# A change to a kernel

A Trainium2 kernel in raw Bass. Each change is traced through the code before it is run; then its result is given, and at the end why.

## The inputs

From the reference program:

~~~python
D_MODEL = 1024
BATCH = 1
SEQ = 512
DEPTH = 1
CONV_WIDTH = D_MODEL
CONV_TAPS = 3
POOL_WIDTH = D_MODEL
POOL_WINDOWS = (2, 4, 8, 16)
N_POOL_GROUPS = len(POOL_WINDOWS)
POOL_GROUP = POOL_WIDTH // N_POOL_GROUPS
N_BRANCHES = 2
IN_COLS = 3 * CONV_WIDTH + POOL_WIDTH + N_BRANCHES * D_MODEL
PEER_HEADS = 8
N_KEYS = 128
N_EXPERTS = N_KEYS * N_KEYS
PEER_TOPK = 16
QUERY_DIM = 256
HALF_QUERY = QUERY_DIM // 2
TOKEN_CHUNK = 128
EPS = 1e-6
kernel_name = "hybrid_shortconv_pool_peer_block"
_drawn_inputs = setup_inputs
def setup_inputs(seed: int = 0) -> dict:
    key = jax.random.key(seed)
    ks = jax.random.split(key, 18)
    f32 = jnp.float32
    L, D = DEPTH, D_MODEL
    nrm = lambda k, shape, sc: (jax.random.normal(k, shape, f32) * sc)
    return {
        "x": jax.random.normal(ks[0], (BATCH, SEQ, D), f32),
        "norm_mix_g": 1.0 + nrm(ks[1], (L, D), 0.02),
        "w_in": nrm(ks[2], (L, D, IN_COLS), D ** -0.5),
        "conv_w": nrm(ks[3], (L, CONV_TAPS, CONV_WIDTH), CONV_TAPS ** -0.5),
        "w_conv_out": nrm(ks[4], (L, CONV_WIDTH, D), CONV_WIDTH ** -0.5),
        "pool_w": nrm(ks[5], (L, N_POOL_GROUPS, POOL_GROUP, POOL_GROUP), POOL_GROUP ** -0.5),
        "pool_scale": 1.0 + nrm(ks[6], (L, POOL_WIDTH), 0.02),
        "w_pool_out": nrm(ks[7], (L, POOL_WIDTH, D), POOL_WIDTH ** -0.5),
        "w_out": nrm(ks[8], (L, D, D), D ** -0.5),
        "norm_ffn_g": 1.0 + nrm(ks[9], (L, D), 0.02),
        "w_query": nrm(ks[10], (L, D, PEER_HEADS * QUERY_DIM), D ** -0.5),
        "sub_keys": nrm(ks[11], (L, PEER_HEADS, 2, N_KEYS, HALF_QUERY), HALF_QUERY ** -0.5),
        "expert_u": nrm(ks[12], (L, N_EXPERTS, D), D ** -0.5),
        "expert_v": nrm(ks[13], (L, N_EXPERTS, D), 0.5),
        "norm_final_g": 1.0 + nrm(ks[14], (D,), 0.02),
    }
def setup_inputs(seed=0):
    import zlib
    import numpy as np
    out = dict(_drawn_inputs(seed))
    spreads = {}
    factors = {}
    for name, (base, spread) in spreads.items():
        noise = np.random.default_rng([zlib.crc32(name.encode()), seed]).standard_normal(out[name].shape)
        drawn = base * np.exp(spread * noise) if base else spread * noise
        out[name] = __import__('jax').numpy.asarray(drawn.astype(out[name].dtype))
    for name, factor in factors.items():
        out[name] = (out[name] * factor).astype(out[name].dtype)
    return out
~~~

## The kernel

This version passes the check below. Parts that the changes do not touch are left out, as marked.

~~~python
from contextlib import ExitStack
import numpy as np
import concourse.bass as bass
import concourse.mybir as mybir
F32, F32R, U32 = mybir.dt.float32, mybir.dt.float32r, mybir.dt.uint32
BF16 = mybir.dt.bfloat16
ALU, ACT, AX = mybir.AluOpType, mybir.ActivationFunctionType, mybir.AxisListType
P = 128
T = 512
D = 1024
NB = D // P
TAPS = 3
WINDOWS = (2, 4, 8, 16)
PAD = max(WINDOWS)
HEADS = 8
TOPK = 16
KEYS = 128
HALVES = 2 * HEADS
CHUNKS = T // P
EPS = 1e-6
X_PARTS = 4
RAW_GROUPS = 2
WARM_PRODUCTS = 24
HALF = D // 2
SLOTS = 4
LOWEST = -3.4028234663852886e38
N_IN, N_POOL = 4 * NB, len(WINDOWS)
AT_POOL = N_IN
AT_GATE = AT_POOL + N_POOL
AT_OUT = AT_GATE + 4 * NB
AT_QUERY = AT_OUT + NB
AT_U = AT_QUERY + HALVES
AT_V = AT_U + KEYS
N_TILES = AT_V + KEYS
GT = P
DT = T - GT
DENSE = slice(GT, T)
PAIRS = HEADS * TOPK
ROW_SLOTS = 4
TOP_A, LOW_B = 4, 4
WIDE = TOP_A * TOPK
CANDS = WIDE + (TOPK - TOP_A) * LOW_B
PAIRS_OF_HEADS = HEADS // 2
TOPK_STEPS = CHUNKS * PAIRS_OF_HEADS - 4
ONEHOT_AT = TOPK_STEPS + 3
ROUND = 2
TOKENS_PER_ROUND = 64
ROUNDS = DT // TOKENS_PER_ROUND
PLAIN_AT = ONEHOT_AT + ROUND * ROUNDS
U_STEPS = KEYS // SLOTS
TOKENS_PER_GROUP = 4
GROUPS_PER_ROUND = TOKENS_PER_ROUND // TOKENS_PER_GROUP
MASKED = 16
MASKS_PER_ROUND = TOKENS_PER_ROUND // MASKED
GATE_PARTS = 3
DOTS_TOPK = 3
DOTS_BEFORE = (1, 1, 1, 1, 1, 1, 1, 2, 1, 1, 1, 1)
DOTS_ROUND = (1, 1, 1, 1, 1, 1, 1, 2)
DOTS_PLAIN = (2, 2, 1, 2)
ROWS_V = (DOTS_TOPK * (TOPK_STEPS // 2 - 1) + sum(DOTS_BEFORE) + ROUNDS * sum(DOTS_ROUND)
          + (U_STEPS - 1 - PLAIN_AT) * sum(DOTS_PLAIN))
KEPT_STEPS = 5
assert U_STEPS - KEPT_STEPS >= PLAIN_AT and KEPT_STEPS == 5
PIECE = 32
N_PIECES = DT // PIECE
BLOCK = 4
E2_BLOCK = BLOCK * SLOTS
G_FIRST = (2 * SLOTS - 1, SLOTS)
USES_GATE = NB
USES_OUT = USES_GATE + NB
USES_QUERY = USES_OUT + NB // SLOTS
USES_U = USES_QUERY + HALVES // SLOTS
USES_V = USES_U + U_STEPS
COL_G_MIX, COL_G_FFN, COL_G_FIN, COL_SCALE, COL_CONV = 0, 8, 16, 24, 32
COL_INV = COL_CONV + TAPS * NB
N_PARAMS = COL_INV + PAD
def g_spans(block):
    first = SLOTS * (BLOCK * block - KEPT_STEPS)
    if first >= 0:
        return ((first, first + E2_BLOCK),)
    if first + E2_BLOCK <= 0:
        return ((first + KEYS, first + KEYS + E2_BLOCK),)
    return ((first + KEYS, KEYS), (0, first + E2_BLOCK))
def g_pieces(block, m):
    first = G_FIRST[min(block, 2) - 1]
    tiles = E2_BLOCK - first
    done = lambda n: -(-N_PIECES * n // tiles) if n > 0 else 0
    return range(done(m - first), done(m - first + 1))
def ds(i, n=1):
    return bass.ds(i, n)
class MemoryMap:
    def __init__(self, nc, at):
        self.nc, self.at = nc, at
    def __call__(self, name, shape, dtype=F32):
        size = (2 if dtype == BF16 else 4) * int(np.prod(shape[1:]))
        tensor = self.nc.alloc_sbuf_tensor_at(name, shape, dtype, offset=self.at)
        self.at += (size + 31) // 32 * 32
        return tensor
class Chain:
    def __init__(self, engine, sem):
        self.engine, self.sem, self.count, self.base = engine, sem, 0, 0
    def enter(self, i, per_pass):
        self.start, self.per_pass, self.count = self.base + self.count, per_pass, 0
        self.base = i * per_pass + self.start
    def leave(self, passes):
        assert self.count == self.per_pass, (self.count, self.per_pass)
        self.base, self.count = self.start + passes * self.per_pass, 0
    def did(self, instruction):
        instruction.then_inc(self.sem, 1)
        self.count += 1
    def wait(self):
        self.engine.wait_ge(self.sem, self.base + self.count)
    def hold(self, carrier):
        self.wait()
        self.engine.sem_inc(carrier, 1)
def build(nc, x_t, params_d, w_in_d, pool_d, gate_d, w_out_d, query_d, keys_d, u_d, v_d, u_rows, out_d,
          act_dram, g_dram):
    ctx = ExitStack()
    with ctx:
        fixed = MemoryMap(nc, (nc.sbuf_base + 31) // 32 * 32)
        h_t = fixed("h_t", [P, NB, T])
# ... lines 122 to 129 left out
        row_stat = fixed("row_stat", [P, T])
        stat = fixed("stat", [P, 5, CHUNKS])
        warm = fixed("warm", [P, 3])
        ones = fixed("ones", [P, P])
# ... lines 134 to 136 left out
        params = fixed("params", [P, N_PARAMS])
# ... lines 138 to 203 left out
        g_in = [region(f"g_in{k}", [P, N_PIECES, E2_BLOCK, PIECE])
                for k, region in enumerate((v_part, MemoryMap(nc, xn_at)))]
        a_f = v_part("a_f", [P, 2, DT])
        a_hi = v_part("a_hi", [P, SLOTS, DT], F32R)
        a_lo = v_part("a_lo", [P, SLOTS, DT], F32R)
        assert v_part.at <= peer.at
        def kept_at(k, b):
            if k == 0:
                return act_in[:, b, :]
            if k == 1:
                if b < 2:
                    return (e1, e2)[b][:].rearrange("p c h r -> p (c h r)")[:, 0:DT]
                return (gate_t, gate_rest)[b - 2][:]
            if k < KEPT_STEPS - 1:
                return kept[:, k - 2, b, :]
            return act_out[:, b, :]
        squares = MemoryMap(nc, xn_at)("squares", [P, NB, T])
        out_sb = MemoryMap(nc, fixed.at)("out_sb", [P, NB, T])
        bank = [ctx.enter_context(nc.psum_tensor(f"bank{b}", [P, T], F32)) for b in range(8)]
        def sem(name):
            return ctx.enter_context(nc.semaphore(name))
# ... lines 225 to 233 left out
        consts = sem("consts")
        squared = sem("squared")
        added = sem("added")
        summed = sem("summed")
        h_ready = sem("h_ready")
        xg_h, xg_l = sem("xg_h"), sem("xg_l")
# ... lines 240 to 255 left out
        masks_ready = sem("masks_ready")
        onehots_used = sem("onehots_used")
        g_copied = sem("g_copied")
        g_stored = [sem(f"g_stored{k}") for k in range(2)]
        act_loaded = [sem(f"act_loaded{b}") for b in range(SLOTS // 2)]
        g_loaded = [sem(f"g_loaded{k}") for k in range(2)]
        af_ready, ah_ready, al_ready = sem("af_ready"), sem("ah_ready"), sem("al_ready")
        acc_done = sem("acc_done")
        h2_ready, out_ready, out_stored = sem("h2_ready"), sem("out_ready"), sem("out_stored")
        x_turned, x_tok_ready = sem("x_turned"), sem("x_tok_ready")
        rows_loaded = [sem(f"rows_loaded{k}") for k in range(ROW_SLOTS)]
        wait_carried = sem("wait_carried")
        experts_ready = sem("experts_ready")
        v_rows_used = sem("v_rows_used")
        rows_used = sem("rows_used")
        dots_gelu = sem("dots_gelu")
        tok_done = sem("tok_done")
        var_ready, root_ready = sem("var_ready"), sem("root_ready")
        diag_ready = sem("diag_ready")
        spread, spread_copied = sem("spread"), sem("spread_copied")
        warmed = sem("warmed")
        held = sem("held")
        dve_step = sem("dve_step")
        block = ctx.enter_context(nc.Block())
        def load_x(engine, k):
            blocks = slice(k * NB // X_PARTS, (k + 1) * NB // X_PARTS)
            engine.dma_start(h_t[:, blocks, :], x_t[:, blocks, :]).then_inc(x_loaded[k], 16)
        @block.sync
        def _(sp):
            def load_raw(source, k, n, slot):
                if not isinstance(n, int) or n >= SLOTS:
                    sp.wait_ge(lo_done, n - SLOTS + 1)
                sp.dma_start(w_raw[:, slot, :], source[ds(k), :, :].rearrange("o p d -> (o p) d")
                             ).then_inc(raw_loaded[slot], 16)
            def load_all(source, first, count, start=0):
                with sp.Fori(start // SLOTS, count // SLOTS) as i:
                    for b in range(SLOTS):
                        load_raw(source, SLOTS * i + b, SLOTS * i + (first + b), b)
            sp.dma_start(params[:], params_d).then_inc(params_loaded, 16)
            for half, loaded in ((0, half_loaded), (1, raw_loaded[0])):
                columns = slice(half * HALF, (half + 1) * HALF)
                sp.dma_start(w_raw[:, 0, columns], w_in_d[0, :, columns]).then_inc(loaded, 16)
            load_x(sp, 2)
            for b in range(1, SLOTS):
                load_raw(w_in_d, b, b, b)
# ... lines 301 to 304 left out
            for k in range(HALVES):
                if k == 2 * SLOTS:
                    sp.wait_ge(job_done, AT_QUERY)
                    sp.dma_start(keys_t[:], keys_d).then_inc(keys_loaded, 16)
                load_raw(query_d, k, AT_QUERY + k, k % SLOTS)
            def load_g(block, piece):
                at = 0
                for begin, end in g_spans(block):
                    sp.dma_start(g_in[block % 2][:, piece, at:at + end - begin, :], g_dram[:, piece, begin:end, :]
                                 ).then_inc(g_loaded[block % 2], 16)
                    at += end - begin
            load_all(u_d, AT_U, KEYS - N_PIECES)
            for k in range(2):
                sp.wait_ge(g_stored[k], 16 * N_PIECES // 2)
            for piece in range(N_PIECES):
                e2 = KEYS - N_PIECES + piece
                load_raw(u_d, e2, AT_U + e2, e2 % SLOTS)
                load_g(0, piece)
            def load_v_group(g):
                e2 = SLOTS * (g - KEPT_STEPS) % KEYS
                for b in range(SLOTS):
                    load_raw(v_d, e2 + b, SLOTS * g + (AT_V + b), b)
                    if b % 2 == 1 and g >= KEPT_STEPS:
                        sp.wait_ge(af_ready, b + 1 if g == KEPT_STEPS else SLOTS * (g - 1) + b + 1)
                        sp.wait_ge(act_stored[b // 2], 16 * (g - KEPT_STEPS + 1))
                        sp.dma_start(act_in[:, b - 1:b + 1, :].rearrange("p b t -> p (b t)"), act_dram[(e2 + b) // 2]
                                     ).then_inc(act_loaded[b // 2], 16)
                    block, m = g // BLOCK + 1, SLOTS * (g % BLOCK) + b
                    if block < U_STEPS // BLOCK:
                        if block == 1 and m == G_FIRST[0]:
                            sp.wait_ge(job_done, AT_V)
                        elif block > 1 and m == G_FIRST[1]:
                            sp.wait_ge(af_ready, E2_BLOCK * (block - 1))
                        for piece in g_pieces(block, m):
                            load_g(block, piece)
            for g in range(U_STEPS):
                load_v_group(g)
            for j in range(NB):
                sp.wait_ge(out_ready, j + 1)
                sp.dma_start(out_d[:, j, :], out_sb[:, j, :]).then_inc(out_stored, 16)
            sp.wait_ge(out_stored, 16 * NB)
        @block.gpsimd
        def _(pool):
            pool.memset(ones[:], 1.0).then_inc(consts, 1)
            pool.memset(z_pad[:, 0:TAPS - 1], 0.0).then_inc(consts, 1)
            pool.memset(p_pad[:, 0:PAD], 0.0).then_inc(consts, 1)
            pool.memset(ident[:], 0.0).then_inc(consts, 1)
            pool.iota(iota_place[:], pattern=[[1, TOPK], [0, TOPK]], base=0, channel_multiplier=0,
                      allow_small_or_imprecise_dtypes=True).then_inc(consts, 1)
            pool.iota(iota_key[:], pattern=[[1, KEYS], [0, 2]], base=0, channel_multiplier=0,
                      allow_small_or_imprecise_dtypes=True).then_inc(consts, 1)
            pool.wait_ge(consts, 6)
            pool.affine_select(out=ident[:], in_=ident[:], compare_op=ALU.not_equal, fill=1.0, base=0,
                               pattern=[[-1, P]], channel_multiplier=1).then_inc(consts, 1)
            def gather(table, r, slot):
                pool.indirect_dma_start(out=rows[:, slot, :], out_offset=None,
                                        in_=table.rearrange("a p d -> (a p) d"),
                                        in_offset=bass.IndirectOffsetOnAxis(ap=expert[:, r:r + 1], axis=0)
                                        ).then_inc(rows_loaded[slot], 16)
            pool.wait_ge(experts_ready, 1)
            pool.wait_ge(x_turned, 2)
            for r in range(PAIRS):
                if r >= ROW_SLOTS:
                    pool.wait_ge(rows_used, r - ROW_SLOTS + 1)
                pool.sem_inc(wait_carried, 1)
                gather(u_rows, r, r % ROW_SLOTS)
            for r in range(PAIRS):
                if r < ROW_SLOTS:
                    pool.wait_ge(rows_used, PAIRS - ROW_SLOTS + r + 1)
                else:
                    pool.wait_ge(v_rows_used, r - ROW_SLOTS + 1)
                pool.sem_inc(wait_carried, 1)
                gather(v_d, r, r % ROW_SLOTS)
        @block.scalar
        def _(act):
            def load_root_table(count):
                act.activation(warm[:, count - 1:count], ones[:, 0:1], ACT.Sqrt).then_inc(warmed, 1)
            def root(count):
                act.wait_ge(var_ready, count)
                act.activation(stat[:, 1, :], stat[:, 0, :], ACT.Sqrt).then_inc(root_ready, 1)
            def split_weight(n, slot, times):
                act.wait_ge(raw_loaded[slot], 16 * times)
                if not isinstance(n, int) or n >= SLOTS:
                    act.wait_ge(job_done, n - SLOTS + 1)
                act.activation(w_hi[:, slot, :], w_raw[:, slot, :], ACT.Copy).then_inc(hi_done, 1)
            load_x(act, 0)
            load_x(act, 1)
            load_x(act, 3)
            def square_x(j):
                act.activation(squares[:, j, :], h_t[:, j, :], ACT.Square).then_inc(squared, 1)
            act.wait_ge(consts, 1)
            load_root_table(1)
            act.wait_ge(params_loaded, 16)
            for j in range(NB):
                if j % (NB // X_PARTS) == 0:
                    act.wait_ge(x_loaded[j * X_PARTS // NB], 16)
                act.activation(xg_hi[j], h_t[:, j, :], ACT.Copy,
                               scale=params[:, COL_G_MIX + j:COL_G_MIX + j + 1]).then_inc(xg_h, 1)
                if j == 0:
                    act.wait_ge(half_loaded, 16)
                    act.activation(w_hi[:, 0, 0:HALF], w_raw[:, 0, 0:HALF], ACT.Copy).then_inc(half_hi, 1)
                if j == 1:
                    act.wait_ge(raw_loaded[0], 16)
                    act.activation(w_hi[:, 0, HALF:], w_raw[:, 0, HALF:], ACT.Copy).then_inc(hi_done, 1)
                    square_x(0)
                    square_x(1)
# ... lines 411 to 415 left out
            split_weight(3, 3, 1)
            act.wait_ge(spread, 1)
            act.activation(row_stat[:], bank[5][:], ACT.Copy).then_inc(spread_copied, 1)
            def norm_block(j):
                act.wait_ge(xn_f, j + 1)
                act.activation(xn_hi[:, j, :], scratch[:, j % 2, :], ACT.Copy).then_inc(xn_h, 1)
            def pool_hi(i):
                act.wait_ge(pf_ready, i + 1)
                act.activation(mix_hi[:, ds(i), :].rearrange("p o t -> p (o t)"), pool_f[:], ACT.Copy
                               ).then_inc(ph_ready, 1)
            def u_high(i):
                act.wait_ge(uf_ready, i + 1)
                act.activation(u_hi[:, ds(i), :].rearrange("p o t -> p (o t)"), u_f[:], ACT.Copy).then_inc(uh_ready, 1)
            for i in range(RAW_GROUPS):
                split_weight(SLOTS * i + 4, 0, i + 2)
# ... lines 431 to 439 left out
            with act.Fori(RAW_GROUPS, NB) as i:
                act.wait_ge(job_done, SLOTS * i + 1)
                act.activation(p_pad[:, PAD:], bank[0][:], ACT.Copy).then_inc(p_copied, 1)
                split_weight(SLOTS * i + 4, 0, i + 2)
                act.wait_ge(job_done, SLOTS * i + 2)
                act.activation(c_sb[:], bank[1][:], ACT.Copy).then_inc(c_copied, 1)
                split_weight(SLOTS * i + 5, 1, i + 2)
                pool_hi(i)
# ... lines 448 to 450 left out
            for g in range(N_POOL):
                act.wait_ge(job_done, AT_POOL + g + 1)
                for jo in range(2):
                    j = 2 * g + jo
                    act.activation(mix_hi[:, j, :], bank[4 + 2 * (g % 2) + jo][:], ACT.Copy,
                                   scale=params[:, COL_SCALE + j:COL_SCALE + j + 1]).then_inc(mh_ready, 1)
                split_weight(AT_GATE + g, g, NB + 2)
            with act.Fori(0, NB) as i:
# ... lines 459 to 464 left out
                act.wait_ge(gf_ready, i + 1)
                act.activation(merged_hi[:, ds(i), :], scratch[:, 0, :], ACT.Copy).then_inc(gh_ready, 1)
            load_root_table(2)
            with act.Fori(0, NB // SLOTS) as i:
                for b in range(SLOTS):
                    split_weight(SLOTS * i + (AT_OUT + SLOTS + b), b, i + (2 * NB + 3))
                    act.wait_ge(h_ready, SLOTS * i + (b + 1))
                    act.activation(scratch[:, b % 2, :], h_t[:, ds(SLOTS * i + b), :], ACT.Square).then_inc(squared, 1)
                    act.activation(xn_hi[:, ds(SLOTS * i + b), :], h_t[:, ds(SLOTS * i + b), :], ACT.Copy,
                                   scale=params[:, ds(SLOTS * i + (COL_G_FFN + b))]).then_inc(xg_h, 1)
            def copy_scores(i, b):
                act.wait_ge(scored, SLOTS * i + (b + 1))
                act.activation(scores[:, :, ds(SLOTS * i + b), :].rearrange("p c o n -> p c (o n)"),
                               bank[4 + b][:].rearrange("p (c n) -> p c n", c=CHUNKS),
                               ACT.Copy).then_inc(scores_ready, 1)
            def query_tile(i, b):
                act.wait_ge(job_done, SLOTS * i + (AT_QUERY + b + 1))
                act.activation(q_sb[:, b, :], bank[b][:], ACT.Copy).then_inc(q_ready, 1)
                split_weight(SLOTS * i + (AT_QUERY + SLOTS + b), b, i + (AT_QUERY // SLOTS + 2))
                if b >= 1:
                    copy_scores(i, b - 1)
            query_tile(0, 0)
            root(2)
            query_tile(0, 1)
            act.wait_ge(spread, 2)
            act.activation(row_stat[:], bank[6][:], ACT.Copy).then_inc(spread_copied, 1)
            query_tile(0, 2)
            query_tile(0, 3)
# ... lines 493 to 499 left out
            for j in range(NB):
# ... lines 501 to 503 left out
                else:
                    act.wait_ge(job_done, AT_QUERY + HALVES)
                act.activation(xn_hi[:, j, :], xn_full[:, j, :], ACT.Copy).then_inc(xn_h, 1)
            query_tile(HALVES // SLOTS - 1, SLOTS - 1)
            copy_scores(HALVES // SLOTS - 1, SLOTS - 1)
            for k in range(2):
                act.wait_ge(x_turned, k + 1)
                act.activation(x_tok[:, k * T:(k + 1) * T], bank[4 + k][:], ACT.Copy).then_inc(x_tok_ready, 1)
            def gelu_tile(step, b):
                act.wait_ge(job_done, SLOTS * step + (AT_U + b + 1))
# ... lines 514 to 528 left out
            def copy_g(s, q):
                k, t = q // 8, TOKENS_PER_GROUP * (q % 8)
                if q % 8 == 0 and (not isinstance(s, int) or s > 0):
                    act.wait_ge(g_stored[k], 16 * s)
                act.wait_ge(onehots_used, GROUPS_PER_ROUND * s + (SLOTS + q + 1))
                act.activation(g_sb[:, k, :, t:t + TOKENS_PER_GROUP].rearrange("p e t -> p t e"),
                               bank[4 + q % SLOTS][:].rearrange("p (t e) -> p t e", e=KEYS),
                               ACT.Copy).then_inc(g_copied, 1)
            def store_g(s, k):
                act.wait_ge(g_copied, GROUPS_PER_ROUND * s + (SLOTS + 8 * (k + 1)))
                act.dma_start(g_dram[:, ds(2 * s + k), :, :].rearrange("p o e t -> p (o e) t"),
                              g_sb[:, k, :, :]).then_inc(g_stored[k], 16)
            def g_round(s):
                for b in range(ROUND * SLOTS):
                    gelu_tile(ROUND * s + (ONEHOT_AT + b // SLOTS), b % SLOTS)
                    for q in (2 * b, 2 * b + 1):
                        copy_g(s, q)
                    if b % SLOTS == SLOTS - 1:
                        store_g(s, b // SLOTS)
# ... lines 548 to 555 left out
            for c in range(CHUNKS):
                act.activation(best[:, c, :, :], best[:, c, :, :], ACT.Exp, scale=stat[:, 3, c:c + 1]
                               ).then_inc(exp_ready, 1)
            for b in range(SLOTS // 2, SLOTS):
# ... lines 560 to 562 left out
            for b in range(SLOTS // 2):
                gelu_tile(TOPK_STEPS + 2, b)
            for k, turned_to in enumerate((e1_b[:], e2_b[:], gate_t[:])):
                act.wait_ge(turned, k + 1)
                act.activation(turned_to, bank[4 + k][:, 0:DT], ACT.Copy).then_inc(turned_copied, 1)
            act.activation(gate_b[:, 0, :], bank[6][:, 0:DT], ACT.Copy).then_inc(turned_copied, 1)
            act.wait_ge(turned_copied, 4)
            act.sem_inc(g_copied, SLOTS)
# ... lines 571 to 579 left out
            def split_a(m, b):
                act.wait_ge(af_ready, m + 1)
                act.activation(a_hi[:, b, :], a_f[:, b % 2, :], ACT.Copy).then_inc(ah_ready, 1)
            for b in range(SLOTS):
                gelu_tile(U_STEPS - 1, b)
                split_a(b, b)
            def v_group(g):
                for b in range(SLOTS):
                    split_weight(SLOTS * g + (AT_V + b), b, g + (AT_V // SLOTS + 1))
                    split_a(SLOTS * g + b, b)
            gelu_dots_at = (SLOTS + PAIRS - ROWS_V) // SLOTS
            for g in range(1, gelu_dots_at + 1):
                v_group(g)
            act.wait_ge(rows_used, PAIRS)
            act.activation(dots[:], dots[:], ACT.Gelu).then_inc(dots_gelu, 1)
            with act.Fori(gelu_dots_at + 1, U_STEPS) as g:
                v_group(g)
            load_root_table(3)
            for j in range(NB):
                act.wait_ge(h2_ready, j + 1)
                act.activation(squares[:, j, :], h_t[:, j, :], ACT.Square).then_inc(squared, 1)
            root(3)
        @block.tensor
        def _(pe):
            def k_block(tensor, slot, k):
                return tensor[:, slot, k * P:(k + 1) * P]
            def tile_product(n, b, uses, act_hi, act_lo, parts=None, base=0, tokens=slice(0, T), used=None,
                             halves=False):
                if halves:
                    pe.wait_ge(half_lo, 1)
                else:
                    pe.wait_ge(lo_done, n + 1)
                pe.wait_ge(bank_free[b], uses)
                for k in range(NB):
                    if halves and k == NB // 2:
                        pe.wait_ge(lo_done, n + 1)
                    if parts is not None:
                        pe.wait_ge(parts, base + k + 1)
                    hi, lo = k_block(w_hi, b, k), k_block(w_lo, b, k)
                    out = bank[b][:, tokens]
                    x_hi, x_lo = (x[k] if isinstance(x, list) else x[:, k, tokens] for x in (act_hi, act_lo))
                    pe.matmul(out, hi, x_hi, start=k == 0, stop=False)
                    pe.matmul(out, hi, x_lo, start=False, stop=False)
                    last = pe.matmul(out, lo, x_hi, start=False, stop=k == NB - 1)
                    if used is not None and k < NB - 1:
                        last.then_inc(used, 1)
                last.then_inc(job_done, 1)
            def sum_squares(to, source, j):
                for c in range(CHUNKS):
                    last = pe.matmul(bank[to][:, c * NB + j:c * NB + j + 1], source[:, c * P:(c + 1) * P],
                                     ones[:, 0:1], start=True, stop=True)
                last.then_inc(summed, 1)
            def spread_inverse(to, count):
                pe.wait_ge(diag_ready, count)
                pe.matmul(bank[to][:], ones[:], row_stat[:], start=True, stop=True).then_inc(spread, 1)
            pe.wait_ge(consts, 1)
            for _ in range(WARM_PRODUCTS):
                pe.matmul(bank[6][:, 0:P], ones[:], ones[:], start=True, stop=True)
            for n in range(SLOTS * RAW_GROUPS):
                tile_product(n, n % SLOTS, n // SLOTS + 1, xg_hi, xg_lo, xg_l if n == 0 else None, halves=n == 0)
                if n == 1:
                    pe.wait_ge(added, 1)
                    sum_squares(4, squares[:, 0, :], 0)
                if n == 2:
                    spread_inverse(5, 1)
            with pe.Fori(RAW_GROUPS, NB) as i:
                for b in range(SLOTS):
# ... lines 647 to 661 left out
            with pe.Fori(0, NB) as i:
                for b, (a_h, a_l) in enumerate(((xn_hi, xn_lo), (xn_hi, xn_lo), (u_hi, u_lo), (mix_hi, mix_lo))):
                    if b == 2:
                        pe.wait_ge(ul_ready, NB)
# ... lines 666 to 671 left out
            def score(i, b):
                pe.wait_ge(q_ready, SLOTS * i + (b + 1))
                for c in range(CHUNKS):
                    last = pe.matmul(bank[4 + b][:, c * KEYS:(c + 1) * KEYS], q_sb[:, b, c * P:(c + 1) * P],
                                     keys_t[:, ds(SLOTS * i + b), :].rearrange("p o n -> p (o n)"),
                                     start=True, stop=True)
                last.then_inc(scored, 1)
            def query_tile(i, b, parts=None, used=None):
                tile_product(SLOTS * i + (AT_QUERY + b), b, i + (USES_QUERY + 1), xn_hi, xn_lo, parts, NB, used=used)
# ... lines 681 to 689 left out
            query_tile(0, 3)
            pe.wait_ge(spread_copied, 2)
            score(0, 2)
            score(0, 3)
# ... lines 694 to 712 left out
            def u_tile(step, b, parts=None):
                tile_product(SLOTS * step + (AT_U + b), b, step + (USES_U + 1), xn_hi, xn_lo, parts, NB, tokens=DENSE)
# ... lines 715 to 722 left out
            pe.wait_ge(gates_ready, 1)
            for k, tensor in enumerate((e1, e2, best)):
                for c in range(1, CHUNKS):
                    last = pe.transpose(bank[4 + k][:, (c - 1) * P:c * P],
# ... lines 727 to 749 left out
            def v_ready(g, b):
                pe.wait_ge(lo_done, SLOTS * g + (AT_V + b + 1))
                pe.wait_ge(al_ready, SLOTS * g + (b + 1))
            def v_block(b, j, first=False, final=False):
                hi, lo = k_block(w_hi, b, j), k_block(w_lo, b, j)
                out = bank[j][:, DENSE]
                pe.matmul(out, hi, a_hi[:, b, :], start=first, stop=False)
                pe.matmul(out, hi, a_lo[:, b, :], start=False, stop=False)
                return pe.matmul(out, lo, a_hi[:, b, :], start=False, stop=final)
            def v_tile(g, b, first=False):
                v_ready(g, b)
                for j in range(NB):
                    if first and j < SLOTS:
                        pe.wait_ge(bank_free[j], USES_V + 1)
                    last = v_block(b, j, first=first)
                last.then_inc(job_done, 1)
            pe.wait_ge(g_copied, SLOTS + DT // TOKENS_PER_GROUP)
            for b in range(SLOTS):
                v_tile(0, b, first=b == 0)
            with pe.Fori(1, U_STEPS - 1) as g:
                for b in range(SLOTS):
                    v_tile(g, b)
            for b in range(SLOTS // 2):
                v_tile(U_STEPS - 1, b)
            pe.wait_ge(tok_done, 1)
            for b in range(SLOTS // 2, SLOTS):
                v_ready(U_STEPS - 1, b)
            for j in range(NB):
                for b in range(SLOTS // 2, SLOTS):
                    v_block(b, j, final=b == SLOTS - 1)
                pe.transpose(bank[j][:, 0:GT], out_tok[:, j * P:(j + 1) * P], ident[:]).then_inc(acc_done, 1)
            for j in range(NB // 2):
                pe.wait_ge(added, 1 + j + 1)
                sum_squares(0, squares[:, 2 * j, :], j)
            spread_inverse(1, 3)
        @block.vector
        def _(dve):
            chain = Chain(dve, dve_step)
            norms = [0]
            def split_weight(n, slot):
                dve.wait_ge(hi_done, n + 1)
                dve.tensor_tensor(w_lo[:, slot, :], w_raw[:, slot, :], w_hi[:, slot, :].bitcast(F32),
                                  ALU.subtract).then_inc(lo_done, 1)
            def inverse_rms(sums, columns):
                norms[0] += 1
                var, rt, y, t, total = (stat[:, k, :] for k in range(5))
                sums = sums[:, 0:CHUNKS * NB].rearrange("p (c j) -> p c j", j=NB)[:, :, 0:columns]
                chain.did(dve.tensor_reduce(total, sums, AX.X, ALU.add))
                chain.wait()
                dve.tensor_scalar(var, total, 1.0 / D, EPS, ALU.mult, ALU.add).then_inc(var_ready, 1)
                dve.wait_ge(root_ready, norms[0])
                chain.did(dve.reciprocal(y, rt))
                chain.wait()
                chain.did(dve.tensor_tensor(t, y, y, ALU.mult))
                chain.wait()
                chain.did(dve.tensor_tensor(t, t, var, ALU.mult))
                chain.wait()
                chain.did(dve.tensor_scalar(t, t, -0.5, 1.5, ALU.mult, ALU.add))
                chain.wait()
                chain.did(dve.tensor_tensor(t, y, t, ALU.mult))
                chain.wait()
                diagonal = [P, CHUNKS, P]
                dve.tensor_tensor(row_stat[:].rearrange("p (c t) -> p c t", c=CHUNKS),
                                  ident[:].unsqueeze(1).broadcast_to(diagonal),
                                  t.unsqueeze(2).broadcast_to(diagonal), ALU.mult).then_inc(diag_ready, 1)
            def norm_full(base, gain_col, j):
                if j >= 2:
                    dve.wait_ge(xn_l, base + j - 1)
                dve.scalar_tensor_tensor(scratch[:, j % 2, :], h_t[:, j, :],
                                         params[:, gain_col + j:gain_col + j + 1], bank[5][:],
                                         ALU.mult, ALU.mult).then_inc(xn_f, 1)
            def norm_low(base, j):
                dve.wait_ge(xn_h, base + j + 1)
                dve.tensor_tensor(xn_lo[:, j, :], scratch[:, j % 2, :], xn_hi[:, j, :].bitcast(F32),
                                  ALU.subtract).then_inc(xn_l, 1)
            for b in range(SLOTS):
                dve.sem_inc(bank_free[b], 1)
            dve.wait_ge(params_loaded, 16)
            for j in range(NB):
                dve.wait_ge(xg_h, j + 1)
                dve.scalar_tensor_tensor(xg_lo[j], h_t[:, j, :], params[:, COL_G_MIX + j:COL_G_MIX + j + 1],
                                         xg_hi[j].bitcast(F32), ALU.mult, ALU.subtract).then_inc(xg_l, 1)
                if j == 0:
# ... lines 833 to 835 left out
                if j == 1:
                    dve.wait_ge(hi_done, 1)
                    dve.tensor_tensor(w_lo[:, 0, HALF:], w_raw[:, 0, HALF:], w_hi[:, 0, HALF:].bitcast(F32),
                                      ALU.subtract).then_inc(lo_done, 1)
                    dve.wait_ge(squared, 2)
                    chain.did(dve.tensor_tensor(squares[:, 0, :], squares[:, 0, :], squares[:, 1, :], ALU.add))
            split_weight(1, 1)
            for j in range(2, NB):
                dve.wait_ge(squared, j + 1)
                chain.wait()
                add = dve.tensor_tensor(squares[:, 0, :], squares[:, 0, :], squares[:, j, :], ALU.add)
                if j < NB - 1:
                    chain.did(add)
                else:
                    add.then_inc(added, 1)
            split_weight(2, 2)
            dve.wait_ge(consts, 7)
            dve.wait_ge(summed, 1)
            inverse_rms(bank[4], 1)
            split_weight(3, 3)
            dve.wait_ge(spread_copied, 1)
            def pool_block(i, window):
                dve.wait_ge(p_copied, i + 1)
                dve.sem_inc(bank_free[0], 1)
                source, width, side = p_pad[:], 1, 0
                while width < window:
                    begin = 2 * width - 1
                    chain.did(dve.tensor_tensor(sums[:, side, begin:], source[:, begin:],
                                                source[:, begin - width:PAD + T - width], ALU.add))
                    chain.wait()
                    source, width, side = sums[:, side, :], 2 * width, 1 - side
                chain.did(dve.tensor_tensor(edge[:, 0:window], source[:, PAD:PAD + window],
                                            params[:, COL_INV:COL_INV + window], ALU.mult))
                chain.did(dve.scalar_tensor_tensor(pool_f[:], source[:, PAD:], 1.0 / window, p_pad[:, PAD:],
                                                   ALU.mult, ALU.subtract))
# ... lines 871 to 873 left out
            def pool_low(i):
                dve.wait_ge(ph_ready, i + 1)
                dve.tensor_tensor(mix_lo[:, ds(i), :].rearrange("p o t -> p (o t)"), pool_f[:],
                                  mix_hi[:, ds(i), :].rearrange("p o t -> p (o t)").bitcast(F32), ALU.subtract
                                  ).then_inc(pl_ready, 1)
            def conv_block(i, raw=False):
                tap = lambda k: params[:, ds(TAPS * i + (COL_CONV + k))]
                dve.wait_ge(c_copied, i + 1)
                dve.sem_inc(bank_free[1], 1)
# ... lines 883 to 900 left out
            def conv_low(i):
                split_weight(SLOTS * i + 7, 3)
                dve.wait_ge(uh_ready, i + 1)
                dve.sem_inc(bank_free[3], 1)
                dve.tensor_tensor(u_lo[:, ds(i), :].rearrange("p o t -> p (o t)"), u_f[:],
                                  u_hi[:, ds(i), :].rearrange("p o t -> p (o t)").bitcast(F32), ALU.subtract
                                  ).then_inc(ul_ready, 1)
            def in_block(i, window):
                pool_block(i, window)
                split_weight(SLOTS * i + 4, 0)
                pool_low(i)
                split_weight(SLOTS * i + 5, 1)
                conv_block(i)
                conv_low(i)
            def scaled_p(i):
                dve.wait_ge(job_done, SLOTS * i + 1)
                dve.tensor_tensor(p_pad[:, PAD:], bank[0][:], row_stat[:], ALU.mult).then_inc(p_copied, 1)
            def scaled_c(i):
                dve.wait_ge(job_done, SLOTS * i + 2)
                dve.tensor_tensor(c_sb[:], bank[1][:], norm_sq[:], ALU.mult).then_inc(c_copied, 1)
# ... lines 921 to 968 left out
            with dve.Fori(0, NB) as i:
# ... lines 970 to 974 left out
                for b, sig in ((2, sig_a), (3, sig_b)):
# ... lines 976 to 979 left out
                    dve.sem_inc(bank_free[b], 1)
                dve.tensor_tensor(scratch[:, 0, :], sig_a[:], sig_b[:], ALU.add).then_inc(gf_ready, 1)
                dve.wait_ge(gh_ready, i + 1)
                dve.tensor_tensor(merged_lo[:, ds(i), :], scratch[:, 0, :], merged_hi[:, ds(i), :].bitcast(F32),
# ... lines 984 to 986 left out
            with dve.Fori(0, NB // SLOTS) as i:
                chain.enter(i, SLOTS)
                for b in range(SLOTS):
                    block_j = h_t[:, ds(SLOTS * i + b), :].rearrange("p o t -> p (o t)")
                    dve.wait_ge(job_done, SLOTS * i + (AT_OUT + b + 1))
                    dve.tensor_tensor(block_j, bank[b][:], block_j, ALU.add).then_inc(h_ready, 1)
                    split_weight(SLOTS * i + (AT_OUT + SLOTS + b), b)
                    dve.wait_ge(squared, SLOTS * i + (NB + b + 1))
                    dve.sem_inc(bank_free[b], 1)
                    chain.wait()
# ... lines 997 to 1004 left out
            dve.sem_inc(h_ready, 1)
            dve.wait_ge(summed, 2)
            inverse_rms(bank[7], 1)
            def u_split(step, b):
                dve.wait_ge(act_ready, SLOTS * step + (b + 1))
                dve.sem_inc(bank_free[b], 1)
                split_weight(SLOTS * step + (AT_U + SLOTS + b), b)
# ... lines 1012 to 1088 left out
            def q_split(i, b):
                dve.wait_ge(q_ready, SLOTS * i + b + 1)
                dve.sem_inc(bank_free[b], 1)
                split_weight(AT_QUERY + SLOTS * (i + 1) + b, b)
            q_split(0, 0)
            q_split(0, 1)
            dve.wait_ge(spread_copied, 2)
            for j in range(NB):
                dve.scalar_tensor_tensor(xn_full[:, j, :], h_t[:, j, :], params[:, COL_G_FFN + j:COL_G_FFN + j + 1],
                                         row_stat[:], ALU.mult, ALU.mult).then_inc(xn_f, 1)
                if j == 1 or j == 5:
                    q_split(0, 2 + j // 4)
            def last_x():
                for j in range(NB):
                    dve.wait_ge(xn_h, NB + j + 1)
                    dve.tensor_tensor(xn_lo[:, j, :], xn_full[:, j, :], xn_hi[:, j, :].bitcast(F32), ALU.subtract
                                      ).then_inc(xn_l, 1)
            def of(split, step):
                return [lambda b=b: split(step, b) for b in range(SLOTS)]
            def dot(r, slot, times):
                dve.wait_ge(rows_loaded[slot], 16 * times)
                dve.scalar_tensor_tensor(rows[:, slot, :], rows[:, slot, :], 1.0, x_tok[:], ALU.mult, ALU.mult,
                                         accum_out=dots[:, ds(r)]).then_inc(rows_used, 1)
            def u_dots(first, count):
                for r in range(first, first + count):
                    dot(r, r % ROW_SLOTS, r // ROW_SLOTS + 1)
# ... lines 1115 to 1151 left out
            def before_masks(n):
                first = rows_done + sum(DOTS_BEFORE[:n])
                u_split(TOPK_STEPS + n // SLOTS, n % SLOTS)
                u_dots(first, DOTS_BEFORE[n])
# ... lines 1156 to 1164 left out
            def mask_keys(n, tokens, buffer):
                shape = [P, MASKED // 2, KEYS, 2]
                keys = iota_key[:].unsqueeze(1).broadcast_to(shape)
                at = lambda tensor: tensor[:, tokens].rearrange("p (s x) -> p s x", x=2).unsqueeze(2).broadcast_to(shape)
                dve.tensor_tensor(masks[buffer][:, GATE_PARTS], keys, at(e2_b), ALU.is_equal).then_inc(keys_masked, 1)
                dve.tensor_tensor(masks[buffer][:, 0], keys, at(e1_b), ALU.is_equal)
            def mask_gates(n, tokens, buffer):
                shape = [P, MASKED // 2, KEYS, 2]
                dve.wait_ge(keys_masked, n + 1)
                for k in range(GATE_PARTS):
                    gates = gate_b[:, k, tokens].rearrange("p (s x) -> p s x", x=2).unsqueeze(2).broadcast_to(shape)
                    last = dve.tensor_tensor(masks[buffer][:, 1 + k], masks[buffer][:, GATE_PARTS], gates, ALU.mult)
                last.then_inc(masks_ready, 1)
            def dve_round(s):
                for b in range(ROUND * SLOTS):
                    n = MASKS_PER_ROUND * s + b // 2 + 1
                    if n < DT // MASKED:
                        tokens = slice(MASKED * n, MASKED * (n + 1))
                        if b % 2 == 0:
                            dve.wait_ge(onehots_used, SLOTS * n)
                            mask_keys(n, tokens, n % 2)
                        else:
                            mask_gates(n, tokens, n % 2)
                    u_split(ROUND * s + (ONEHOT_AT + b // SLOTS), b % SLOTS)
                    u_dots(rows_done + sum(DOTS_ROUND[:b]), DOTS_ROUND[b])
# ... lines 1190 to 1229 left out
            def mask_lo(m, b):
                dve.wait_ge(ah_ready, m + 1)
                dve.tensor_tensor(a_lo[:, b, :], a_f[:, b % 2, :], a_hi[:, b, :].bitcast(F32), ALU.subtract
                                  ).then_inc(al_ready, 1)
# ... lines 1234 to 1237 left out
            def v_row(r, slot, times):
                dve.wait_ge(rows_loaded[slot], 16 * times)
                if r > 0:
                    dve.wait_ge(v_rows_used, r)
                dve.scalar_tensor_tensor(out_tok[:], rows[:, slot, :], dots[:, ds(r)], out_tok[:], ALU.mult, ALU.add
                                         ).then_inc(v_rows_used, 1)
            def v_split(g, b):
                mask_a(g, b)
                split_weight(SLOTS * g + (AT_V + b), b)
                mask_lo(SLOTS * g + b, b)
# ... lines 1248 to 1253 left out
                    u_dots(ROWS_V + m - SLOTS, 1)
                if m == first_row - 1:
                    chain.did(dve.memset(out_tok[:], 0.0))
                    dve.wait_ge(dots_gelu, 1)
                    chain.did(dve.tensor_tensor(dots[:], dots[:], flat(best), ALU.mult))
                    chain.wait()
                while m >= first_row and v_done < min(PAIRS, -(-PAIRS * (m - first_row + 1) // (KEYS - 1 - first_row))):
                    v_row(v_done, v_done % ROW_SLOTS, (PAIRS + v_done) // ROW_SLOTS + 1)
                    v_done += 1
            assert v_done == PAIRS
            dve.wait_ge(v_rows_used, PAIRS)
            dve.sem_inc(tok_done, 1)
            def add_pair(j):
                dve.wait_ge(squared, 2 * NB + 2 * j + 2)
                dve.tensor_tensor(squares[:, 2 * j, :], squares[:, 2 * j, :], squares[:, 2 * j + 1, :],
                                  ALU.add).then_inc(added, 1)
            for j in range(NB):
                dve.wait_ge(acc_done, j + 1)
                dve.tensor_tensor(h_t[:, j, :], bank[j][:], h_t[:, j, :], ALU.add).then_inc(h2_ready, 1)
                if j >= 3 and j % 2 == 1:
                    add_pair((j - 3) // 2)
            add_pair(NB // 2 - 1)
            dve.wait_ge(summed, 2 + NB // 2)
            inverse_rms(bank[0], NB // 2)
            dve.wait_ge(spread, 3)
            for j in range(NB):
                dve.scalar_tensor_tensor(out_sb[:, j, :], h_t[:, j, :],
                                         params[:, COL_G_FIN + j:COL_G_FIN + j + 1], bank[1][:],
                                         ALU.mult, ALU.mult).then_inc(out_ready, 1)
def tiles(w):
    return w.reshape(NB, P, -1, P).transpose(2, 1, 0, 3).reshape(-1, P, D)
def per_channel(v):
    return v.reshape(NB, P).T
def kernel(x, norm_mix_g, w_in, conv_w, w_conv_out, pool_w, pool_scale, w_pool_out, w_out, norm_ffn_g,
           w_query, sub_keys, expert_u, expert_v, norm_final_g):
    import concourse.bacc as bacc
    from concourse.bass_utils import run_bass_kernel_spmd
    a = {k: np.asarray(v) for k, v in locals().items() if k not in ("bacc", "run_bass_kernel_spmd")}
    w = tiles(a["w_in"][0]).reshape(6, NB, P, D)
    by_block = lambda *parts: np.stack(parts, 1).reshape(-1, P, D)
    inv_count = np.broadcast_to(1.0 / np.arange(1, PAD + 1, dtype=np.float32), (P, PAD)).astype(np.float32)
    conv_cols = a["conv_w"][0].reshape(TAPS, NB, P).transpose(2, 1, 0).reshape(P, NB * TAPS)
    pool_tiles = a["pool_w"][0].reshape(N_POOL, 2, P, 2 * P).transpose(0, 2, 1, 3).reshape(N_POOL, P, 4 * P)
    arrays = {
        "x_t": a["x"][0].T.reshape(NB, P, T).transpose(1, 0, 2),
        "params": np.concatenate([per_channel(a["norm_mix_g"][0]), per_channel(a["norm_ffn_g"][0]),
                                  per_channel(a["norm_final_g"]), per_channel(a["pool_scale"][0]),
                                  conv_cols, inv_count], 1),
        "w_in": by_block(w[3], w[1], w[2], w[0]),
        "pool": np.concatenate([pool_tiles, np.zeros_like(pool_tiles)], 2),
        "gate": by_block(w[4], w[5], tiles(a["w_conv_out"][0]), tiles(a["w_pool_out"][0])),
        "w_out": tiles(a["w_out"][0]),
# ... lines 1306 to 1313 left out
    aps = [nc.dram_tensor(k, v.shape, F32, kind="ExternalInput").ap() for k, v in arrays.items()]
    out = nc.dram_tensor("out", (P, NB, T), F32, kind="ExternalOutput").ap()
    act_dram = nc.dram_tensor("act_dram", (KEYS // 2, P, 2 * DT), F32, kind="Internal").ap()
    g_dram = nc.dram_tensor("g_dram", (P, N_PIECES, KEYS, PIECE), F32, kind="Internal").ap()
# ... lines 1318 to 1321 left out
~~~

## The check

Each version is built for the chip and then run in the instruction-level simulator with its race detector on. The run must end, and the outputs must be finite and agree with the reference within bounds. A version can fail by a data race, a semaphore race, a deadlock, NaN or inf, wrong values, a read of memory that it has not written, or a refusal by the build. The simulator fills memory that was never written with NaN and refuses most reads of bytes that still belong to an earlier tile. The race detector takes semaphore waits and drains, with what follows from them, as order. Queue order serves between TensorE's matmuls and transposes, except in the row-tile case below; on another engine it does not order a compute instruction's write after an earlier compute instruction's read, whatever the distance. It also counts as data races, when nothing orders them, two engines on one PSUM bank and 32-partition quadrant, reads included; two matmuls from different row tiles of one tiling mode into one bank and quadrant; and two Pool instructions in which different Q7 cores both read or both write the same 16 partitions, the cores being counted from each operand's start partition. A wait on an engine's compute instruction covers its earlier compute instructions. Most reads of SBUF or PSUM bytes last written under another tensor's name are refused, padding included.

## Change 1, to the kernel above

~~~diff
--- before.py
+++ after.py
@@ -22,6 +22,9 @@
 RAW_GROUPS = 2
 WARM_PRODUCTS = 24
 HALF = D // 2
+LAST_PRODUCTS = 8
+FINAL_SUMS = NB // 2 + 1
+BY_POOL = (2, 5)
 SLOTS = 4
 LOWEST = -3.4028234663852886e38
 N_IN, N_POOL = 4 * NB, len(WINDOWS)
@@ -274,6 +277,7 @@
         diag_ready = sem("diag_ready")
         spread, spread_copied = sem("spread"), sem("spread_copied")
         warmed = sem("warmed")
+        gained, pool_ready = sem("gained"), sem("pool_ready")
         held = sem("held")
         dve_step = sem("dve_step")
         block = ctx.enter_context(nc.Block())
@@ -339,8 +343,8 @@
                             load_g(block, piece)
             for g in range(U_STEPS):
                 load_v_group(g)
-            for j in range(NB):
-                sp.wait_ge(out_ready, j + 1)
+            for k, j in enumerate(j for j in range(NB) if j not in BY_POOL):
+                sp.wait_ge(out_ready, k + 1)
                 sp.dma_start(out_d[:, j, :], out_sb[:, j, :]).then_inc(out_stored, 16)
             sp.wait_ge(out_stored, 16 * NB)
         @block.gpsimd
@@ -375,6 +379,10 @@
                     pool.wait_ge(v_rows_used, r - ROW_SLOTS + 1)
                 pool.sem_inc(wait_carried, 1)
                 gather(v_d, r, r % ROW_SLOTS)
+            pool.wait_ge(spread_copied, 3)
+            for k, j in enumerate(BY_POOL):
+                pool.wait_ge(gained, k + 1)
+                pool.tensor_tensor(out_sb[:, j, :], squares[:, 2 * k, :], row_stat[:], ALU.mult).then_inc(pool_ready, 1)
         @block.scalar
         def _(act):
             def load_root_table(count):
@@ -598,7 +606,16 @@
             for j in range(NB):
                 act.wait_ge(h2_ready, j + 1)
                 act.activation(squares[:, j, :], h_t[:, j, :], ACT.Square).then_inc(squared, 1)
+            for k, j in enumerate(BY_POOL):
+                act.wait_ge(summed, 2 + k + 1)
+                act.activation(squares[:, 2 * k, :], h_t[:, j, :], ACT.Copy,
+                               scale=params[:, COL_G_FIN + j:COL_G_FIN + j + 1]).then_inc(gained, 1)
             root(3)
+            act.wait_ge(spread, 3)
+            act.activation(row_stat[:], bank[1][:], ACT.Copy).then_inc(spread_copied, 1)
+            for k, j in enumerate(BY_POOL):
+                act.wait_ge(pool_ready, k + 1)
+                act.dma_start(out_d[:, j, :], out_sb[:, j, :]).then_inc(out_stored, 16)
         @block.tensor
         def _(pe):
             def k_block(tensor, slot, k):
@@ -778,9 +795,14 @@
                 for b in range(SLOTS // 2, SLOTS):
                     v_block(b, j, final=b == SLOTS - 1)
                 pe.transpose(bank[j][:, 0:GT], out_tok[:, j * P:(j + 1) * P], ident[:]).then_inc(acc_done, 1)
-            for j in range(NB // 2):
+            for j in range(NB // 2 - 1):
                 pe.wait_ge(added, 1 + j + 1)
                 sum_squares(0, squares[:, 2 * j, :], j)
+            for j in (NB - 2, NB - 1):
+                pe.wait_ge(squared, 2 * NB + j + 1)
+                sum_squares(0, squares[:, j, :], j - NB // 2 + 1)
+            for _ in range(LAST_PRODUCTS):
+                pe.matmul(bank[2][:, 0:P], ones[:], ones[:], start=True, stop=True)
             spread_inverse(1, 3)
         @block.vector
         def _(dve):
@@ -800,13 +822,11 @@
                 dve.wait_ge(root_ready, norms[0])
                 chain.did(dve.reciprocal(y, rt))
                 chain.wait()
-                chain.did(dve.tensor_tensor(t, y, y, ALU.mult))
+                chain.did(dve.scalar_tensor_tensor(t, y, -0.5, y, ALU.mult, ALU.mult))
                 chain.wait()
                 chain.did(dve.tensor_tensor(t, t, var, ALU.mult))
                 chain.wait()
-                chain.did(dve.tensor_scalar(t, t, -0.5, 1.5, ALU.mult, ALU.add))
-                chain.wait()
-                chain.did(dve.tensor_tensor(t, y, t, ALU.mult))
+                chain.did(dve.scalar_tensor_tensor(t, t, 1.5, y, ALU.add, ALU.mult))
                 chain.wait()
                 diagonal = [P, CHUNKS, P]
                 dve.tensor_tensor(row_stat[:].rearrange("p (c t) -> p c t", c=CHUNKS),
@@ -1272,11 +1292,10 @@
                 dve.tensor_tensor(h_t[:, j, :], bank[j][:], h_t[:, j, :], ALU.add).then_inc(h2_ready, 1)
                 if j >= 3 and j % 2 == 1:
                     add_pair((j - 3) // 2)
-            add_pair(NB // 2 - 1)
-            dve.wait_ge(summed, 2 + NB // 2)
-            inverse_rms(bank[0], NB // 2)
+            dve.wait_ge(summed, 2 + FINAL_SUMS)
+            inverse_rms(bank[0], FINAL_SUMS)
             dve.wait_ge(spread, 3)
-            for j in range(NB):
+            for j in (j for j in range(NB) if j not in BY_POOL):
                 dve.scalar_tensor_tensor(out_sb[:, j, :], h_t[:, j, :],
                                          params[:, COL_G_FIN + j:COL_G_FIN + j + 1], bank[1][:],
                                          ALU.mult, ALU.mult).then_inc(out_ready, 1)
~~~

### Trace

1. The hunks in order.
   - Constants `LAST_PRODUCTS = 8`, `FINAL_SUMS = 5`, `BY_POOL = (2, 5)`.
   - New semaphores `gained`, `pool_ready`.
   - SP stores six blocks of `out_sb`, counted by `out_ready`, and still waits for `out_stored` at 128.
   - Pool gains two multiplies: `squares[:, 0 or 2]` by `row_stat` into `out_sb[:, 2 or 5]`.
   - ACT gains two scaled copies of `h_t` into `squares`, a copy of `bank[1]` into `row_stat`, and two stores.
   - PE sums squares 0, 2, 4, 6, 7 into `bank[0]`, runs eight products into `bank[2]`, then spreads into `bank[1]`.
   - DVE's Newton step in `inverse_rms` is fused.
   - DVE drops the last `add_pair`, waits for `summed` at 7, reduces five columns and scales six blocks.

2. Does the store count close? SP issues j = 0, 1, 3, 4, 6, 7 with waits `out_ready` 1 to 6. DVE's generator yields the same six in the same order. ACT adds two increments of 16 for j = 2, 5. The total is 8 × 16 = 128, and the wait `16 * NB` needs every one of them. ACT stores after `pool_ready` 1 and 2, which Pool's writes of blocks 2 and 5 increment.

3. Is any final sum missing or counted twice? `add_pair` runs at j = 3, 5, 7 with arguments 0, 1, 2, so `added` goes from 1 to 4. PE waits 2, 3, 4 and writes columns 0, 1, 2 from blocks 0, 2, 4. For j = 6 and 7 the column is j − 4 + 1 = 3 and 4, after `squared` 23 and 24. ACT's earlier squares total 16, being 8 for the first norm and 8 for the second, which fits `2 * NB + 2 * j + 2` in `add_pair`. Blocks 0+1, 2+3, 4+5, 6 and 7 give all eight. `summed` rises from 2 to 7, and `columns` = 5 fits under the stride NB = 8.

4. Does PE's traffic on banks 0 and 2 meet DVE's additions of the bank into `h_t`? The first sum needs `added` 2, which follows `squared` 18 and hence DVE's reads of banks 0 and 1. `added` 2 is also incremented by an instruction after DVE's j = 3 addition. The eight products into `bank[2]` come after `squared` 24, which follows `h2_ready` 8. DVE's reads of all eight banks are done by then. The spread into `bank[1]` comes later still, after `diag_ready` 3.

5. Does ACT overwrite `squares` while it is being read? `squares[:, 0, :]` is overwritten after `summed` 3, when PE's sum over block 0 has completed. `squares[:, 2, :]` follows `summed` 4, the sum of that block. DVE's `add_pair` for the blocks preceded those sums. Deadlock is not possible here: ACT has issued all eight squares before these waits, and PE and DVE need nothing further from it for `summed` 3 and 4. `root(3)` comes next; DVE produces `var_ready` 3 only after `summed` 7, which PE reaches without ACT's new copies.

6. Is the fused algebra right? Old: y·(1.5 − 0.5·y²·var). New: t = (y·(−0.5))·y, then t·var, then (t + 1.5)·y. These are equal. `chain.wait()` remains between each dependent pair, and the chain count adapts because the calls are outside any `enter`/`leave` shown for this use.

7. Are Pool's operands ordered and legal? `squares`, `row_stat` and `out_sb` are all SBUF fp32, so Pool touches no PSUM. It waits for `spread_copied` 3; ACT made 1 and 2 at the first two spreads, and the third is the new copy. `gained` 1 and 2 come from ACT before that copy. The `out_sb` space overlays the peer-era buffers, but `spread_copied` 3 follows `spread` 3, which follows the DVE diagonal and the end of PE's accumulation. ACT's own earlier work is covered by its later instruction. Both multiplies use all partitions from 0, so each Q7 core keeps to its own 16.

8. Does ACT's write of `row_stat` meet the matmul reading it? `act.wait_ge(spread, 3)` waits for the completion of `spread_inverse(1, 3)`, whose moving operand is `row_stat[:]`. DVE's diagonal write is before that matmul through `diag_ready` 3. No final DVE instruction reads `row_stat`.

9. Who reads `bank[1]` after the third spread, and is there an order between them? ACT: `act.wait_ge(spread, 3)` then `act.activation(row_stat[:], bank[1][:], ACT.Copy)`. DVE: `dve.wait_ge(spread, 3)` then six `scalar_tensor_tensor` instructions with input `bank[1][:]`. Both engines are released by the same increment, the one on the spreading matmul. Each reads 128 partitions × 512 fp32, the whole 2 KiB bank in all four quadrants.

10. Could another line separate the two? ACT's copy increments `spread_copied`, but only Pool waits for its value 3; DVE's final loop carries no such wait. In the other direction, DVE's instructions increment `out_ready`, which only SP waits for. ACT's preceding instruction is `root(3)`, whose `var_ready` 3 was incremented before DVE's reciprocal, so it says nothing about the final loop. The earlier two spreads differ: DVE there takes `dve.wait_ge(spread_copied, 1)` and `2` and then goes through SBUF. Before this change the last spread had a single reader.

11. Does read against read count? The Trainium skill's PSUM page states that two engines on one bank and quadrant at once raise `PSUM_COLLISION`, reads against reads included, measured for ScalarE read with VectorE read, with mostly wrong data for the colliding readers. The check names the same pair as a data race. Nothing orders the two reads, so it holds on every schedule, and the shared release makes actual overlap likely.

12. Remaining place: `out_sb` blocks 2 and 5 are written by Pool while DVE writes the other six. The columns are disjoint 2 KiB pieces per partition, so nothing is shared. DVE and ACT both only read `h_t` there.

13. Weighing: counts, sums, algebra, buffer reuse and stores close in steps 2 to 8 and 12. The single fault is ACT's copy of `bank[1]` beside DVE's reads of it, both released by `spread` 3. It is met near the end of the run and should be reported as a PSUM bank conflict, ahead of any comparison of values. The forecast is a data race.

Verdict before the run: it fails with a data race (chance of passing: 4 in 100).

### Result

The version failed with a data race.

~~~text
PsumBankConflict: PSUM bank conflict (core 0): Activation READ(bank1) and the earlier DVE READ(bank1) both use PSUM bank 1, partitions 0-31, and nothing orders them: the earlier instruction is DVE instruction #1881 and engine Activation is only synchronized with DVE instructions through #1875.
Prior Instruction I-10195 : DVE TensorScalarPtr out=[dt.float32@out_sb_121_set+3584:[[4096, 128], [1, 512]]] in=[dt.float32@h_t_49_set+3584:[[4096, 128], [1, 512]], dt.float32@params_63_set+23:[[72, 128], [1, 1]], dt.float32@bank1_set:[[512, 128], [1, 512]]] op0=AluOpType.mult reverse0=False op1=AluOpType.mult reverse1=False apply_transpose=False is_tensor_scalar_addr=False is_scalar_tensor_tensor=True is_tensor_tensor_scan=False negate_second_output=False  update:S[out_ready]++1
Current Instruction I-3602 : ACT Activation wait:S[spread]>=3 out=[dt.float32@row_stat_56_set:[[512, 128], [1, 512]]] in=[dt.float32@bank1_set:[[512, 128], [1, 512]], 0, 1, 0] func=ActivationFunctionType.Copy  update:S[spread_copied]++1
~~~

## Trying a fix

Steps 9 to 11 found this: ACT's `bank1` copy I-3602 waits for `spread` 3. DVE #1881 writes `out_sb` at element 3584, block 7, the last of the six scalings; ACT is ordered only through #1875. DVE must wait for that copy's `spread_copied` 3.

~~~diff
--- before.py
+++ after.py
@@ -1295,5 +1295,5 @@
             dve.wait_ge(summed, 2 + FINAL_SUMS)
             inverse_rms(bank[0], FINAL_SUMS)
-            dve.wait_ge(spread, 3)
+            dve.wait_ge(spread_copied, 3)
             for j in (j for j in range(NB) if j not in BY_POOL):
                 dve.scalar_tensor_tensor(out_sb[:, j, :], h_t[:, j, :],
~~~

ACT's copy waits for `spread` 3 and increments `spread_copied` from 2 to 3, so DVE's six reads of `bank[1]` follow both the spreading matmul and that copy. The copy needs only `spread` 3 after `root(3)`, and `var_ready` 3 precedes DVE's new wait, so no cycle arises. No count, buffer or value changes. Pool's work, the other new part, appears ordered; a small risk remains of a fault hidden behind the first. Chance of passing: 93 in 100.

The patched version passed the check.

The pass confirms that the wait for `spread_copied` 3 orders ACT's copy of `bank[1]` before DVE's six reads, with counts and values intact; the patched version was not run on a chip. It cures the fault: the copy and the six scalings can no longer meet on `bank[1]`. "DVE must wait" is too strong: ACT waiting for `out_ready` 6 would also order the reads. "The other new part" omits the five sums and fused Newton step.

## Why change 1 failed

The deciding rule is in the check and the Trainium skill's PSUM page: two engines on one bank and 32-partition quadrant conflict, reads included. Before the change DVE was the only reader of `bank[1]` after the last spread, so its wait on the matmul sufficed.

A chip's results would be at risk if the reads overlap: that page reports ScalarE read with VectorE read raising `PSUM_COLLISION`, with mostly wrong data read. That overlap on a chip was not run.

The trace in hindsight. The forecast of a data race was right, and steps 9 to 11 decided it. One side remark is too wide: step 10 says that after `spread_copied` 1 and 2 DVE goes through SBUF. The second norm does read `row_stat`, but the printed `norm_full` takes `bank[5][:]`, the bank of the first spread, and its calls, if any, are in left-out lines. What separates such a read from ACT's copy is the wait for `spread_copied` 1, and the last spread lacked a wait of that kind. The verdict does not rest on that remark. Recounted: `out_stored` 8 × 16 = 128, `squared` 23 and 24 for the last two sums, and `summed` 2 + 5 = 7. Step 7's remark that `out_sb` "overlays the peer-era buffers" rests partly on left-out memory-map lines. The pass of the patched version, which keeps the Pool multiplies, the fused Newton step, the five sums and the store split, settles those doubts for the checker.

To carry over. When a change brings a second engine to a PSUM bank, even only to read, check that a wait orders the two accesses or that they lie in different banks or different 32-partition quadrants; a shared wait on the producing matmul orders neither reader after the other.
